# A change to a kernel

A Trainium2 kernel in raw Bass. Each change is traced through the code before it is run; then its result is given, and at the end why.

## The inputs

From the reference program:

~~~python
D_MODEL = 2048
BATCH = 1
SEQ = 512
DEPTH = 1
GRID_W = 64
CTX_LEN = 256
D_MIX = D_MODEL
D_FOURIER = D_MIX // 2
N_FOURIER_GROUPS = 4
FOURIER_GROUP = D_FOURIER // N_FOURIER_GROUPS
D_LRU = D_MIX - D_FOURIER
N_LRU_HEADS = 8
LRU_HEAD = D_LRU // N_LRU_HEADS
LRU_CONV = 4
LRU_C = 8.0
D_FF = 5632
FFN_CONV = 3
N_MOD = 6
EPS = 1e-6
POS_BASE = 10000.0
kernel_name = "hybrid_fourier_rglru_dit_block"
_drawn_inputs = setup_inputs
def setup_inputs(seed: int = 0) -> dict:
    key = jax.random.key(seed)
    ks = jax.random.split(key, 32)
    f32 = jnp.float32
    nrm = lambda k, shape, s: jax.random.normal(k, shape, f32) * s
    u = jax.random.uniform(ks[16], (DEPTH, 2, D_LRU), f32, 0.9, 0.999)
    a_base = u ** (1.0 / LRU_C)
    lam = jnp.log(a_base) - jnp.log1p(-a_base)
    return {
        "x": nrm(ks[0], (BATCH, SEQ, D_MODEL), 1.0),
        "c": nrm(ks[1], (BATCH, D_MODEL), 1.0),
        "ctx": nrm(ks[2], (BATCH, CTX_LEN, D_MODEL), 1.0),
        "c_ctx": nrm(ks[3], (D_MODEL,), 1.0),
        "w_ada": nrm(ks[4], (DEPTH, D_MODEL, N_MOD * D_MODEL), 0.5 * D_MODEL ** -0.5),
        "b_ada": nrm(ks[5], (DEPTH, N_MOD * D_MODEL), 0.01),
        "g_mix_pre": 1.0 + nrm(ks[6], (DEPTH, D_MODEL), 0.02),
        "g_mix_post": 1.0 + nrm(ks[7], (DEPTH, D_MODEL), 0.02),
        "g_ffn_pre": 1.0 + nrm(ks[8], (DEPTH, D_MODEL), 0.02),
        "g_ffn_post": 1.0 + nrm(ks[9], (DEPTH, D_MODEL), 0.02),
        "w_in": nrm(ks[10], (DEPTH, D_MODEL, D_FOURIER + 2 * D_LRU), D_MODEL ** -0.5),
        "conv_lru_w": nrm(ks[11], (DEPTH, LRU_CONV, D_LRU), LRU_CONV ** -0.5),
        "conv_lru_b": nrm(ks[12], (DEPTH, D_LRU), 0.01),
        "w_rec_gate": nrm(ks[13], (DEPTH, 2, N_LRU_HEADS, LRU_HEAD, LRU_HEAD), LRU_HEAD ** -0.5),
        "b_rec_gate": nrm(ks[14], (DEPTH, 2, D_LRU), 0.01),
        "w_in_gate": nrm(ks[15], (DEPTH, 2, N_LRU_HEADS, LRU_HEAD, LRU_HEAD), LRU_HEAD ** -0.5),
        "b_in_gate": nrm(ks[17], (DEPTH, 2, D_LRU), 0.01),
        "lru_lambda": lam,
        "w_fourier": nrm(ks[18], (DEPTH, N_FOURIER_GROUPS, FOURIER_GROUP, FOURIER_GROUP), FOURIER_GROUP ** -0.5),
        "b_fourier": nrm(ks[19], (DEPTH, D_FOURIER), 0.01),
        "w_out": nrm(ks[20], (DEPTH, D_MIX, D_MODEL), D_MIX ** -0.5),
        "w_up": nrm(ks[21], (DEPTH, D_MODEL, 2 * D_FF), D_MODEL ** -0.5),
        "conv_ffn_w": nrm(ks[22], (DEPTH, FFN_CONV, 2 * D_FF), FFN_CONV ** -0.5),
        "conv_ffn_b": nrm(ks[23], (DEPTH, 2 * D_FF), 0.01),
        "w_down": nrm(ks[24], (DEPTH, D_FF, D_MODEL), D_FF ** -0.5),
    }
def setup_inputs(seed=0):
    import zlib
    import numpy as np
    out = dict(_drawn_inputs(seed))
    spreads = {}
    factors = {'ctx': 5.817,
     'b_ada': 4.136,
     'g_mix_pre': 7.998,
     'g_mix_post': 8.0,
     'g_ffn_pre': 24.392,
     'g_ffn_post': 31.977,
     'conv_lru_b': 8.0,
     'b_rec_gate': 64.0,
     'b_in_gate': 64.0,
     'b_fourier': 64.0,
     'conv_ffn_b': 49.079}
    for name, (base, spread) in spreads.items():
        noise = np.random.default_rng([zlib.crc32(name.encode()), seed]).standard_normal(out[name].shape)
        drawn = base * np.exp(spread * noise) if base else spread * noise
        out[name] = __import__('jax').numpy.asarray(drawn.astype(out[name].dtype))
    for name, factor in factors.items():
        out[name] = (out[name] * factor).astype(out[name].dtype)
    return out
~~~

## The kernel

This version passes the check below. Parts that the changes do not touch are left out, as marked.

~~~python
from contextlib import ExitStack
import numpy as np
import concourse.bass as bass
from concourse import mybir
F32 = mybir.dt.float32
F32R = mybir.dt.float32r
ALU = mybir.AluOpType
ACT = mybir.ActivationFunctionType
ds = bass.ds
P = 128
D = 2048
KT = D // P
L = 512
# ... lines 14 to 31 left out
OUT_H = {}
for _m in range(4):
    OUT_H[_m] = (UF[-1] + 2 + _m, UF[-1] + 6 + _m)
for _m in range(4, KT):
    OUT_H[_m] = (UF[-1] + 10 + 2 * (_m - 4), UF[-1] + 11 + 2 * (_m - 4))
FIRST = 3
UP, DOWN = {}, {}
_n = OUT_H[KT - 1][1] + 1
FFN0 = _n
# ... lines 41 to 53 left out
H = L // 2
# ... lines 55 to 66 left out
LAST = [(_m, 0, L) for _m in range(4)] + [(_m, 0, H) for _m in range(4, KT)] + [(_m, H, L) for _m in range(4, KT)]
SPLIT = KT
DOWN_TILE = {DOWN[_c] + _u: KT * _c + 2 * _u + 2 for _c in range(NCH) for _u in range(KT // 2)}
COUNT = {}
for _n in range(UNITS):
    COUNT[_n] = _n + 1 - sum(_d <= _n for _d in DOWN_TILE)
AFTER_OUT = {0: (), 1: (), 2: (OUT_H[4][1],), 3: OUT_H[5]}
# ... lines 74 to 80 stand in the diff
ASLOTS = 3
ACOL = 1024
COLS = (0, 1, 2, 4, 3, 6, 7)
STRIPS = 5
EARLY = 8
STRIPS_AT = {OUT_H[4][1]: (0, 1)}
for _i in range(2, EARLY):
    STRIPS_AT[OUT_H[_i + 5][0]] = (_i,)
FFN_ADA = 5
ADA_RING = []
for _q in range(len(COLS) * KT):
# ... lines 92 to 98 stand in the diff
ADA_FREE = (0, 1, 2, 0, 3, 5, 6)
SUM_AFTER = {7: 2, 11: 3}
TAKE_AT = {8: 2, 12: 3}
ADA_OUT = (0, 0, 1, 2, 3, 3, 3, 4, 4, 4, 4, 3, 3, 3, 2, 0)
# ... lines 103 to 107 left out
for _name, _n in (("ones", P), ("ident", P), ("pick", 4), ("quarters", 4), ("cond", 2 * KT), ("b_ada", 6 * KT), ("g_mix_pre", KT), ("g_mix_post", KT),
# ... lines 109 to 120 left out
class Chain:
    def __init__(self, eng, sem):
        self.eng, self.sem, self.k = eng, sem, 0
    def step(self, ins):
        ins.then_inc(self.sem, 1)
# ... lines 126 to 128 left out
def build(nc, x1_d, x_t, ctx_t, par_d, late_d, stream, ada0, adabg, gates_d, tabs_d, wf_d, out_t):
    ctx = ExitStack()
    with ctx:
        def sem(name):
            return ctx.enter_context(nc.semaphore(name))
# ... lines 134 to 141 left out
        mod_x = sbuf(ctx, "mod_x", [P, 6 * KT])
# ... lines 143 to 148 left out
        late_raw, h_hi = twice(ctx, "late_raw", "h_hi", [P, KT, L])
        x0, h_lo = twice(ctx, "x0", "h_lo", [P, KT, L])
# ... lines 151 to 158 left out
        def tile(t, k, a=0, b=L):
            return t[:, ds(k * L + a, b - a)]
        ones, ident, pick, quarters = pcol("ones"), pcol("ident"), pcol("pick"), pcol("quarters")
        gain_x, gain_c, gain_y, gain_f, gain_d = (gain[:, KT * i:KT * i + KT] for i in range(5))
# ... lines 163 to 209 left out
        with ExitStack() as s:
            x1 = sbuf(s, "x1", [P, KT, L])
        t_raw, t_lo = twice(fin, "t_raw", "t_lo", [P, 4, 3 * H])
        t_hi = sbuf(fin, "t_hi", [P, 4, 3 * H], F32R)
# ... lines 214 to 216 left out
        acc = sbuf(fin, "acc", [P, KT * L])
        with ExitStack() as s:
            late_par = sbuf(s, "late_par", [P, NLATE])
            sq1 = sbuf(s, "sq1", [P, 2, L])
            ss1 = sbuf(s, "ss1", [P, L])
            ss_z = sbuf(s, "ss_z", [P, L])
# ... lines 223 to 240 left out
        def hi_unit(n):
# ... lines 242 to 244 left out
            return h_hi[:, 2 * i:2 * i + 2, :].rearrange("p k l -> p (k l)")
        def lo_unit(n):
# ... lines 247 to 249 left out
            return h_lo[:, 2 * i:2 * i + 2, :].rearrange("p k l -> p (k l)")
        def sums_of(n):
            if WSUM[n]:
                return sums1_raw[:, :], sums1_hi[:, :], sums1_lo[:, :]
# ... lines 254 to 259 stand in the diff
            return ada_raw0[:, :] if s == 0 else ada_raw12[:, s - 1, :]
        def sq_home(k):
            if k % 6 < 2:
                return sq0[:, k % 6, :]
            home = ada_raw0 if k % 6 < 4 else ada_acc0
# ... lines 265 to 267 left out
        def strip_raw(i):
            if i < EARLY:
                return acc[:, ds((12 + 2 * (i % 2)) * L, 2 * L)]
# ... lines 271 to 275 left out
        bank = [ctx.enter_context(nc.psum_tensor(f"bank{i}", [P, 512], F32)) for i in range(8)]
# ... lines 277 to 292 left out
        x_posed, sq_done, sq_added = sem("x_posed"), sem("sq_done"), sem("sq_added")
# ... lines 294 to 298 left out
        xz_added, diag_made, spread = sem("xz_added"), sem("diag_made"), sem("spread")
# ... lines 300 to 318 left out
        yc_rounded, yc_ready, y_copied = sem("yc_rounded"), sem("yc_ready"), sem("y_copied")
        h2_pre, h2_rounded, h2_ready = (sem(n) for n in ("h2_pre", "h2_rounded", "h2_ready"))
# ... lines 321 to 345 left out
        OUT_BANK = (0, 1, 3, 4)
# ... lines 347 to 349 left out
        def _(sp):
            def load_unit(n):
                if n >= UNITS - KEPT:
                    sp.wait_ge(*used(DOWN[NCH - 1] - 1))
                elif BEFORE[n] >= 0:
                    sp.wait_ge(*used(BEFORE[n]))
                sp.dma_start(raw_unit(n), stream[n]).then_inc(raw_sem(n)[0], 16)
            def load_a0(u):
                if u >= A0SLOTS:
                    sp.wait_ge(a0_used, u - A0SLOTS + 1)
                sp.dma_start(ada0_raw[:, u % A0SLOTS, :], ada0[u]).then_inc(a0_in[u % A0SLOTS], 16)
            sp.dma_start(x0[:, 0:4, :], x_t[:, 0:4, :]).then_inc(x_in[0], 16)
            sp.dma_start(pos0[:, :], late_d[:, NCONV:NLATE]).then_inc(pos_in, 16)
            sp.dma_start(par[:, :], par_d).then_inc(par_in, 16)
            for i in range(1, 4):
                sp.dma_start(x0[:, 4 * i:4 * i + 4, :], x_t[:, 4 * i:4 * i + 4, :]).then_inc(x_in[i], 16)
            for i in range(2):
                sp.dma_start(c0[:, 8 * i:8 * i + 8, :], ctx_t[:, 8 * i:8 * i + 8, :]).then_inc(c_in[i], 16)
# ... lines 368 to 373 left out
            for h in range(HEADS):
                if h > 0:
                    sp.wait_ge(gates_done, 2 * h)
                sp.dma_start(g_raw[:, :], gates_d[h]).then_inc(gate_in, 16)
                for n in range(SLOT0 + 4 * h + 4, SLOT0 + 4 * h + 8):
                    load_unit(n)
            def load_strip(i):
                if i > 1:
                    sp.wait_ge(strip_used, i - 1)
                sp.dma_start(strip_raw(i), adabg[STRIPS * KT + i]).then_inc(strip_in[i % 2], 16)
            def load_late_strips():
                sp.wait_ge(*used(OUT_H[KT - 1][1]))
                for i, half_of in enumerate((x0, late_raw)):
                    at = STRIPS * KT + EARLY + 4 * i
                    sp.dma_start(half_of[:, KT // 2:KT, :].rearrange("p (i k) l -> p i (k l)", k=2),
                                 adabg[at:at + 4].rearrange("i p c -> p i c")).then_inc(strip_late[i], 16)
            for n in range(SLOT0 + 4 * HEADS + 4, UNITS):
                load_unit(n)
                if n in STRIPS_AT:
                    if n == OUT_H[4][1]:
                        sp.wait_ge(yc_ready, KT)
                    for i in STRIPS_AT[n]:
                        load_strip(i)
                if n == FFN0 + 3:
# ... lines 398 to 404 stand in the diff
                sp.dma_start(half_of[:, KT // 2:KT, :], x1_d[:, 8 * i:8 * i + 8, :]).then_inc(x1_in_again, 16)
            for i in range(2 * KT):
                k, at = i % KT, i // KT * H
                if i < KT:
                    sp.wait_ge(out_pool, i + 1)
                else:
                    sp.wait_ge(out_ready, i - KT + 1)
                sp.dma_start(out_t[:, k, at:at + H], x1_back(k)[:, at:at + H]).then_inc(stored, 16)
            sp.wait_ge(stored, 16 * 2 * KT)
        @block.gpsimd
        def _(pool):
# ... lines 416 to 445 left out
            for i in range(4):
                pool.dma_start(x1[:, 4 * i:4 * i + 4, :], x_t[:, 4 * i:4 * i + 4, :]).then_inc(x1_in[i], 16)
# ... lines 448 to 450 left out
            for k in range(KT):
                pool.wait_ge(tail_scaled, k + 1)
                x = x1_back(k)[:, 0:H]
                nc.gpsimd.tensor_tensor(x, x, tile(acc, k, 0, H), ALU.add).then_inc(out_pool, 1)
        @block.scalar
        def _(act):
# ... lines 457 to 468 left out
            def square(dst, src, n, fewer=0):
                if n > 1:
                    act.wait_ge(sq_added, n - 1 + fewer)
                a.activation(dst, src, ACT.Square).then_inc(sq_done, 1)
            def std(b, rms):
                a.activation(rms, b[:, 0:rms.shape[-1]], ACT.Sqrt, bias=eps[:, :], scale=1.0 / D).then_inc(std_done, 1)
# ... lines 475 to 481 left out
            for k in range(KT):
                act.wait_ge(x_posed, k // 4 + 1)
                if k >= 12:
                    act.wait_ge(sq_added, 8 + 2 * ((k - 12) // 2))
                elif k >= 6:
                    act.wait_ge(sq_added, k - 5)
                a.activation(sq_home(k), x0[:, k, :], ACT.Square).then_inc(sq_done, 1)
            def square_c(k):
# ... lines 490 to 493 left out
                elif k > 1:
                    act.wait_ge(sq_added, KT - 2)
# ... lines 496 to 498 left out
            act.wait_ge(sq_added, KT)
# ... lines 500 to 510 left out
            def round_h(c):
                for k in range(2 * c, 2 * c + 2):
                    act.wait_ge(h_pre, 2 * k + 1)
                    a.activation(h_hi[:, k, :], x0[:, k, :], ACT.Identity, bias=mod_x[:, k:k + 1]).then_inc(h_rounded, 1)
                    act.wait_ge(h_pre, 2 * k + 2)
                    a.activation(hc_hi[:, k, :], c0[:, k, :], ACT.Identity, bias=mod_c[:, k:k + 1]).then_inc(h_rounded, 1)
# ... lines 517 to 527 left out
            def seeds(h):
                taps, bias = pcol("lru_conv_w", h * 4 + 2, 1), pcol("lru_conv_b", h, 1)
# ... lines 530 to 533 left out
                a.activation(xc[:, h % 2, C:C + L], bx[:, :], ACT.Identity, bias=bias, scale=taps).then_inc(xc_seed, 1)
                a.activation(xc[:, h % 2, 0:C], bc[:, 0:C], ACT.Identity, bias=bias, scale=taps).then_inc(xc_seed, 1)
            def sigmoids(h, d):
# ... lines 537 to 543 left out
                a.activation(lru_i[:, d, 0:C], bank[7][:, C:2 * C], ACT.Sigmoid, bias=bi).then_inc(gates_read, 1)
# ... lines 545 to 620 left out
            def round_yc(n):
# ... lines 622 to 624 left out
                a.activation(h_hi[:, n, :], src, ACT.Copy).then_inc(yc_rounded, 1)
# ... lines 626 to 678 left out
            def out_tile(m):
                act.wait_ge(*used(OUT_H[m][1]))
                b = bank[OUT_BANK[m % 4]]
                if m == KT - 1:
                    a.activation(tile(acc, m), b[:, :], ACT.Copy).then_inc(y_copied, 1)
                square(sq1[:, 0, :], b[:, :], KT + 2 * m)
                if m > 0:
                    act.wait_ge(sq_added, KT + 2 * m)
                a.activation(sq1[:, 1, :], b[:, :], ACT.Square, scale=gain_y[:, m:m + 1]).then_inc(sq_done, 1)
                if m < KT - 1:
                    a.activation(tile(acc, m), b[:, :], ACT.Copy).then_inc(y_copied, 1)
            act.wait_ge(yc_ready, KT)
            act.wait_ge(z_scale, 1)
            for m in range(KT):
                out_tile(m)
                hi(*AFTER_OUT[m])
            act.wait_ge(sums_y, 1)
            a.activation(tot[:, 4:8], bank[7][:, 0:4], ACT.Sqrt, bias=eps[:, :], scale=1.0 / D).then_inc(std_done, 1)
            act.wait_ge(x1_total, 1)
            a.activation(tot[:, 12:16], tot[:, 8:12], ACT.Sqrt, bias=eps[:, :], scale=1.0 / D).then_inc(std_done, 1)
# ... lines 699 to 706 stand in the diff
                    a.activation(ada_acc1[:, 0:2 * P], bank[2][:, 0:2 * P], ACT.Copy).then_inc(strip_copied, 1)
            def seed(src, dst, at, done):
                a.activation(dst, src, ACT.Identity, bias=lcol(late_par, "ffn_conv_b", at, 1),
                             scale=lcol(late_par, "ffn_conv_w", at * 3 + 1, 1)).then_inc(done, 1)
# ... lines 711 to 720 left out
            def seeds_of(n):
                if n > 1:
                    act.wait_ge(ffn_split, n - 1)
                if n < CH:
                    b = UP_BANK(n)
                    gate, value = bank[b[0]][:, :], bank[b[1]][:, :]
                    act.wait_ge(*used(FFN0 + 3 * FIRST + n if n < FIRST else UP[0, n] + 3))
# ... lines 728 to 739 left out
            for n in range(FIRST):
                u = FFN0 + 3 * FIRST + n
# ... lines 742 to 750 left out
            a.activation(first_of_two(h_hi[:, KT // 2:KT, :]), first_of_two(acc[:, KT // 2 * L:KT * L].rearrange("p (k l) -> p k l", l=L)),
# ... lines 752 to 755 left out
            def copy_first(n):
                act.wait_ge(*used(UP[n // CH, n % CH] + 2))
                act.wait_ge(conv_v, n)
                a.activation(up_sum[:, 0:H], bank[UP_BANK(n)[2]][:, 0:H], ACT.Copy).then_inc(first_copied, 1)
# ... lines 760 to 776 left out
            def tail_root(half):
                act.wait_ge(totals, half + 1)
                a.activation(tot[:, 2 * half:2 * half + 2], bank[4 + half][:, 0:2], ACT.Sqrt, bias=eps[:, :], scale=1.0 / D).then_inc(std_done, 1)
# ... lines 780 to 794 left out
        def _(pe):
# ... lines 796 to 803 left out
            for k in range(6):
                pe.wait_ge(sq_done, k + 1)
                t.matmul(bank[0][:, :], ones, sq_home(k), start=k == 0, stop=False).then_inc(sq_added, 1)
            for i in range(5):
                pe.wait_ge(sq_paired, i + 1)
                t.matmul(bank[0][:, :], ones, sq_home(7 + 2 * i), start=False, stop=i == 4).then_inc(sq_added, 2)
# ... lines 810 to 826 left out
            def add_c(k):
                pe.wait_ge(csq_done, k + 1)
                t.matmul(bank[1][:, 0:C], ones, csq_home(k), start=k == 0, stop=k == KT - 1).then_inc(csq_added, 1)
# ... lines 830 to 882 left out
            def half(out, n, which):
                pe.wait_ge(lo_done, n + 1)
                for j in range(8):
                    k = 8 * which + j
                    mm = three(out, *block_of(n, j), h_hi[:, k, :], h_lo[:, k, :], k == 0, k == KT - 1)
                mm.then_inc(unit_used, 1)
# ... lines 889 to 1013 left out
            def out_rest(*ks):
                for k in ks:
                    pe.wait_ge(yc_ready, k + 1)
                for m in range(4):
                    n = OUT_H[m][1]
                    pe.wait_ge(lo_done, n + 1)
                    for k in ks:
                        mm = three(bank[OUT_BANK[m]][:, :], *block_of(n, k - 8), h_hi[:, k, :], h_lo[:, k, :], False, k == KT - 1)
# ... lines 1022 to 1061 left out
                    mm = t.matmul(bank[2][32 * q:32 * q + 1, 0:256], csil[:, 2 * i:2 * i + 1], strip_raw(i)[:, 256 * q:256 * q + 256],
                                  start=i == 0, stop=i == KT - 1, tile_position=(0, 32 * q))
                mm.then_inc(strip_used, 1)
            def turn_strips():
                pe.wait_ge(strip_copied, 1)
# ... lines 1067 to 1092 stand in the diff
            token_sums(sq1[:, 1, :], bank[1], False, True).then_inc(sums_z, 1)
            pe.wait_ge(xz_added, KT)
            token_sums(ss_xz, bank[6], True, True).then_inc(sums_xz, 1)
# ... lines 1096 to 1103 stand in the diff
                    k = 4 * kg + j
                    pe.wait_ge(h2_ready, k + 1)
                    for pair in pairs:
                        b = UP_BANK(pair)
                        for i in range(2):
                            mm = three(bank[b[i]][:, :], *block_of(FFN0 + FIRST * kg + pair, 4 * i + j), h_hi[:, k, :], h_lo[:, k, :],
# ... lines 1110 to 1125 left out
            def four_tiles(n, kg, b, first, last):
                pe.wait_ge(lo_done, n + 1)
                for j in range(4):
                    k = 4 * kg + j
                    for i in range(2):
                        mm = three(bank[b[i]][:, :], *block_of(n, 4 * i + j), h_hi[:, k, :], h_lo[:, k, :], k == first, k == last)
                mm.then_inc(unit_used, 1)
            def seven_products(n, w, b):
# ... lines 1134 to 1141 left out
                for ab in range(2):
                    q = 2 * w + ab
                    k = KT // 2 + 2 * q
                    b11, b21 = ((h_hi[:, i, 0:H], h_lo[:, i, 0:H]) for i in (k, k + 1))
                    b22 = h_hi[:, k + 1, H:L], h_lo[:, k + 1, H:L]
                    t4 = t_hi[:, q, 2 * H:3 * H], t_lo[:, q, 2 * H:3 * H]
                    product(common[:, 0:H], block_of(n, ab), b11, q == 0, False)
# ... lines 1149 to 1191 left out
            for i, kg in enumerate((2, 3, 0, 1)):
# ... lines 1193 to 1199 left out
            def last_down(i, ks):
                m, a0, a1 = LAST[i]
                for k in ks:
                    mm = three(bank[m % 4][:, 0:a1 - a0], *block_of(DOWN[c] + m // 2, CH * (m % 2) + k), act_hi[:, k, a0:a1],
                               act_lo[:, k, a0:a1], k == 0, k == CH - 1)
                if k == CH - 1:
                    mm.then_inc(down_done, 1)
            def tail_totals(half):
                pe.wait_ge(sq_added, 3 * KT - 2 + (len(LAST) if half else SPLIT))
                for j in range(2):
                    at = half * H + P * j
# ... lines 1211 to 1217 stand in the diff
            for i in range(4):
                pe.wait_ge(lo_done, DOWN[c] + i // 2 + 1)
                last_down(i, range(CH - 1))
            pe.wait_ge(ffn_split, FT)
# ... lines 1222 to 1235 left out
        def _(dve):
            chain = Chain(dve, dve_chain)
            v = nc.vector
            def lo(*units):
                for n in units:
                    dve.wait_ge(hi_done, n + 1)
                    if n in WSUM:
                        v.tensor_tensor(lo_unit(n), raw_unit(n), hi_unit(n).bitcast(F32), ALU.subtract)
                        raw, high, low = sums_of(n)
                        v.tensor_tensor(low, raw, high.bitcast(F32), ALU.subtract).then_inc(lo_done, 1)
                    else:
                        v.tensor_tensor(lo_unit(n), raw_unit(n), hi_unit(n).bitcast(F32), ALU.subtract).then_inc(lo_done, 1)
            def add_square(ss, sq, n, first=False, fewer=0):
                dve.wait_ge(sq_done, n + 1)
                if first:
                    v.tensor_copy(ss, sq).then_inc(sq_added, 1)
                else:
                    dve.wait_ge(sq_added, n + fewer)
                    v.tensor_tensor(ss, ss, sq, ALU.add).then_inc(sq_added, 1)
# ... lines 1255 to 1259 left out
            def eat_ada(blocks):
                nonlocal eaten
                for _i in range(blocks):
# ... lines 1263 to 1266 left out
                    dst, scale = ada_acc(n), csil[:, 2 * k:2 * k + 1]
                    if k == 0:
                        if ADA_FREE[n]:
                            dve.wait_ge(ada_summed, ADA_FREE[n])
                        v.tensor_scalar(dst, ada_raw(s), scale, None, ALU.mult).then_inc(ada_eaten, 1)
                    else:
                        dve.wait_ge(ada_eaten, q)
                        v.scalar_tensor_tensor(dst, ada_raw(s), scale, dst, ALU.mult, ALU.add).then_inc(ada_eaten, 1)
                    eaten += 1
            def take_ada(n, b, col=0):
                dve.wait_ge(ada_summed, n + 1)
                at = 2 * KT + 8 * COLS[n]
                v.tensor_tensor(mod_x[:, at:at + 8], b[:, col:col + 8], pcol("b_ada", at, 8), ALU.add).then_inc(ada_read, 1)
# ... lines 1280 to 1298 left out
            def modulate(c):
# ... lines 1300 to 1309 left out
                for k in range(2 * c, 2 * c + 3):
# ... lines 1311 to 1315 left out
                    if k > 2 * c:
# ... lines 1317 to 1320 left out
                        v.scalar_tensor_tensor(hc_lo[:, j, :], c0[:, j, :], mod_c[:, j:j + 1], hc_hi[:, j, :].bitcast(F32),
                                               ALU.add, ALU.subtract).then_inc(h_ready, 1)
# ... lines 1323 to 1346 left out
            def convolve(h):
                bx, bc = ux_bank(h)
                dve.wait_ge(xc_seed, 2 * h + 2)
                for tap, off in ((0, -2), (1, -1), (3, 1)):
                    w = pcol("lru_conv_w", h * 4 + tap, 1)
                    for b, at, n in ((bx, C, L), (bc, 0, C)):
                        first, last = max(0, -off), min(n, n - off)
                        dst = xc[:, h % 2, at + first:at + last]
                        if tap:
                            chain.wait()
                        ins = v.scalar_tensor_tensor(dst, b[:, first + off:last + off], w, dst, ALU.mult, ALU.add)
                        if tap == 3 and at == 0:
                            ins.then_inc(xc_done, 1)
# ... lines 1360 to 1373 left out
            def finish_head(h):
                for d in range(2):
# ... lines 1376 to 1379 left out
                    if d == 0:
                        ins = v.tensor_tensor_scan(lru_u[:, d, :], lru_r[:, d, :], lru_i[:, d, :], 0.0, ALU.mult, ALU.add)
                    else:
# ... lines 1383 to 1386 left out
                        ins = v.tensor_tensor_scan(o, a, b, lru_u[:, d, 0:1], ALU.mult, ALU.add)
                    ins.then_inc(scan_done, 1)
# ... lines 1389 to 1393 left out
            def split_chan():
                dve.wait_ge(chan_hi_done, 1)
                v.tensor_tensor(chan_lo[:, :, :], chan_raw[:, :, :], chan_hi[:, :, :].bitcast(F32), ALU.subtract).then_inc(chan_lo_done, 1)
            def split_tok():
                dve.wait_ge(tok_hi_done, 1)
                v.tensor_tensor(tok_lo[:, :, :], tok_raw[:, :, :], tok_hi[:, :, :].bitcast(F32), ALU.subtract).then_inc(tok_lo_done, 1)
            def split_wf(g):
                dve.wait_ge(wf_hi_done, g + 1)
                v.tensor_tensor(wf_lo[:, :, :], wf_raw[:, :, :], wf_hi[:, :, :].bitcast(F32), ALU.subtract).then_inc(wf_lo_done, 1)
# ... lines 1403 to 1405 left out
            def fourier_input(n):
# ... lines 1407 to 1418 left out
                v.tensor_tensor(eo_lo[:, t, :, :], eo[:, :, :], eo_hi[:, t, :, :].bitcast(F32), ALU.subtract).then_inc(eo_split, 1)
            def split_m(g):
                for t in range(2):
                    dve.wait_ge(m_rounded, g * 2 + t + 1)
                    v.tensor_tensor(m_lo[:, t, :], bank[M_BANK[t]][:, :], m_hi[:, t, :].bitcast(F32), ALU.subtract).then_inc(m_split, 1)
            def split_p(g):
                for t in range(2):
                    dve.wait_ge(p_rounded, g * 2 + t + 1)
                    v.tensor_tensor(p_lo[:, t, :], bank[P_BANK[t]][:, :], p_hi[:, t, :].bitcast(F32), ALU.subtract).then_inc(p_split, 1)
            def read_nyq(g):
# ... lines 1429 to 1436 left out
                bias = pcol("b_fourier", g * 2, 2)
# ... lines 1438 to 1458 left out
            def split_yc(*tiles):
                for n in tiles:
                    src = tile(y_lru, n) if n < HEADS else tile(y_four, n - HEADS)
                    dve.wait_ge(yc_rounded, n + 1)
                    v.tensor_tensor(h_lo[:, n, :], src, h_hi[:, n, :].bitcast(F32), ALU.subtract).then_inc(yc_ready, 1)
# ... lines 1464 to 1466 left out
            for h in range(HEADS):
                n0 = SLOT0 + 4 * h
                dve.wait_ge(xc_round, h + 1)
                v.tensor_tensor(xc_lo[:, :], xc[:, h % 2, :], xc_hi[:, :].bitcast(F32), ALU.subtract).then_inc(xc_split, 1)
# ... lines 1471 to 1474 left out
                v.tensor_tensor(g_lo[:, :], g_raw[:, :], g_hi[:, :].bitcast(F32), ALU.subtract).then_inc(gate_lo, 1)
# ... lines 1476 to 1532 left out
            v.tensor_tensor(gain_y, mod_x[:, 2 * KT:3 * KT], pcol("g_mix_post"), ALU.mult).then_inc(z_scale, 1)
# ... lines 1534 to 1550 left out
            def place(i):
                dve.wait_ge(x1_in[i // 2], 16)
                v.tensor_tensor(*positions(x1, late_par, 2 * i, 2), ALU.add).then_inc(x_posed, 1)
            def cross(k):
                dve.wait_ge(y_copied, k + 1)
                dve.wait_ge(x_posed, 4 + k // 2 + 1)
                if k == 0:
                    v.scalar_tensor_tensor(ss_xz[:, :], tile(acc, k), gain_y[:, k:k + 1], x1[:, k, :],
                                           ALU.mult, ALU.mult).then_inc(xz_added, 1)
                else:
                    dve.wait_ge(xz_added, k)
                    chain.step(v.scalar_tensor_tensor(prod[:, :], tile(acc, k), gain_y[:, k:k + 1], x1[:, k, :], ALU.mult, ALU.mult))
# ... lines 1563 to 1566 left out
            for m in range(KT - 1):
                n = KT + 2 * m
                add_square(ss1[:, :], sq1[:, 0, :], n, first=m == 0)
                add_square(ss_z[:, :], sq1[:, 1, :], n + 1, first=m == 0)
                lo(*AFTER_OUT[m][:2])
# ... lines 1572 to 1578 left out
                lo(*AFTER_OUT[m][2:])
                if m in TAKE_AT:
                    take_ada(TAKE_AT[m], bank[5])
            dve.wait_ge(y_copied, KT)
            dve.wait_ge(x_posed, 12)
            dve.wait_ge(xz_added, KT - 1)
            chain.step(v.scalar_tensor_tensor(prod[:, :], tile(acc, KT - 1), gain_y[:, KT - 1:KT], x1[:, KT - 1, :], ALU.mult, ALU.mult))
            chain.wait()
            v.tensor_tensor(ss_xz[:, :], ss_xz[:, :], prod[:, :], ALU.add).then_inc(xz_added, 1)
            dve.wait_ge(ada_read, FFN_ADA - 1)
# ... lines 1589 to 1599 stand in the diff
            dve.wait_ge(sums_xz, 1)
            dve.wait_ge(sums_z, 1)
            chain.step(v.tensor_tensor(q, r1, bank[1][:, 0:4], ALU.mult))
            chain.wait()
# ... lines 1604 to 1606 left out
            chain.wait()
            v.tensor_tensor(q, q, tot[:, 0:4], ALU.add).then_inc(x1_total, 1)
            def residual(k):
                chain.step(v.scalar_tensor_tensor(tile(acc, k), tile(acc, k), gain_y[:, k:k + 1], bank[5][:, :], ALU.mult, ALU.mult))
# ... lines 1611 to 1620 stand in the diff
                turned_cols = bank[7][:, 8:16].rearrange("p (j q) -> p q j", j=2)
                new = mod_x[:, at:at + 8].rearrange("p (q j) -> p q j", j=2)
                bias = pcol("b_ada", at, 8).rearrange("p (q j) -> p q j", j=2)
                v.tensor_tensor(new, turned_cols, bias, ALU.add).then_inc(strip_read, 1)
                dve.wait_ge(strip_read, 1)
                chain.step(v.scalar_tensor_tensor(gain_f[:, half_k:KT], mod_x[:, at:at + 8], 1.0, pcol("g_ffn_pre", half_k, half_k),
                                                  ALU.add, ALU.mult))
            for k in range(KT):
                if k == 5:
# ... lines 1630 to 1642 stand in the diff
                                                  ALU.mult, ALU.add))
                chain.wait()
                v.scalar_tensor_tensor(dst[:, 0:L - 1], b[:, 1:L], lcol(late_par, "ffn_conv_w", at * 3 + 2, 1), dst[:, 0:L - 1],
                                       ALU.mult, ALU.add).then_inc(done, 1)
            def split_act(n, q):
                dve.wait_ge(ffn_round, n + 1)
                v.tensor_tensor(act_lo[:, q, :], cg[:, q % 2, :], act_hi[:, q, :].bitcast(F32), ALU.subtract).then_inc(ffn_split, 1)
            shifts = mod_x[:, 3 * KT + KT // 2:4 * KT]
            apart = small[:, 0:4]
            by_two = shifts.rearrange("p (q two) -> p q two", two=2)
            chain.step(v.tensor_tensor(apart, by_two[:, :, 1], by_two[:, :, 0], ALU.subtract))
            chain.wait()
            dve.wait_ge(x1_kept, 16 * 4)
            for q in range(4):
                k = KT // 2 + 2 * q
                a1, a2, b1, b2 = tile(acc, k, 0, H), tile(acc, k, H, L), tile(acc, k + 1, 0, H), tile(acc, k + 1, H, L)
                shift = shifts[:, 2 * q + 1:2 * q + 2]
                t2, t3, t4 = (t_raw[:, q, i * H:i * H + H] for i in range(3))
                chain.step(v.scalar_tensor_tensor(t3, b2, apart[:, q:q + 1], a2, ALU.add, ALU.subtract))
                chain.wait()
                chain.step(v.tensor_tensor(a2, a2, a1, ALU.subtract))
                chain.wait()
                chain.step(v.scalar_tensor_tensor(t2, b2, shift, a2, ALU.add, ALU.subtract))
                chain.wait()
                v.scalar_tensor_tensor(t4, b1, shift, t2, ALU.add, ALU.subtract).then_inc(t_made, 1)
            for q in range(4):
                dve.wait_ge(t_rounded, q + 1)
                v.tensor_tensor(t_lo[:, q, :], t_raw[:, q, :], t_hi[:, q, :].bitcast(F32), ALU.subtract).then_inc(t_ready, 1)
# ... lines 1671 to 1683 left out
            def sum_blocks(n):
# ... lines 1685 to 1700 left out
                v.tensor_tensor(r3, r2, s2, ALU.subtract).then_inc(blocks_summed, 1)
# ... lines 1702 to 1718 left out
            def add_down(c, m):
                dve.wait_ge(down_done, c * KT + m + 1)
                if c == 0:
                    v.tensor_copy(tile(acc, m), bank[4 + m % 4][:, :]).then_inc(down_added, 1)
                else:
                    v.tensor_tensor(tile(acc, m), tile(acc, m), bank[4 + m % 4][:, :], ALU.add).then_inc(down_added, 1)
# ... lines 1725 to 1734 left out
            v.tensor_tensor(first_of_two(h_lo[:, KT // 2:KT, :]), first_of_two(acc[:, KT // 2 * L:KT * L].rearrange("p (k l) -> p k l", l=L)),
                            first_of_two(h_hi[:, KT // 2:KT, :]).bitcast(F32), ALU.subtract).then_inc(t_ready, 1)
# ... lines 1737 to 1741 left out
            for c in range(1, NCH):
                for p in range(CH):
# ... lines 1744 to 1755 left out
                    if u + 5 in WSUM:
# ... lines 1757 to 1759 left out
                        lo(u + 5)
                    else:
                        lo(u + 5)
                        common_sums(n)
                        lo(u + 6)
                    if p == 0:
# ... lines 1766 to 1768 left out
                        lo(d + 3)
# ... lines 1770 to 1772 left out
                        for m in range(KT):
                            add_down(c - 1, m)
                            if m in (3, 5, 7, 9, 11):
                                lo(d + 4 + (m - 3) // 2)
# ... lines 1777 to 1780 left out
                        lo(d + 9)
            assert eaten == len(COLS) * KT
            chain.step(v.tensor_tensor(gain_d, mod_x[:, 5 * KT:6 * KT], pcol("g_ffn_post"), ALU.mult))
# ... lines 1784 to 1786 left out
            lo(DOWN[c] + 3)
            multiply(FT - 1)
            split_act(FT - 1, CH - 1)
            def add_last(i):
                m, a0, a1 = LAST[i]
                dve.wait_ge(down_done, c * KT + i + 1)
                v.tensor_tensor(tile(acc, m, a0, a1), tile(acc, m, a0, a1), bank[m % 4][:, 0:a1 - a0], ALU.add).then_inc(down_added, 1)
            def last_square(i):
                _, a0, a1 = LAST[i]
                add_square(ss2[:, a0:a1], cg[:, i % 2, 0:a1 - a0], i + 3 * KT, first=(i == 0), fewer=-2)
            def tail_factor(half):
                rms = tot[:, 2 * half:2 * half + 2]
                inverse_rms(4 + half, rms)
                for j in range(2):
                    at = half * H + P * j
                    ins = v.tensor_scalar(cv[:, at:at + P], ident, tot[:, 2 * half + j:2 * half + j + 1], None, ALU.mult)
# ... lines 1803 to 1809 stand in the diff
            for i in range(len(LAST)):
                add_last(i)
                if i > 0:
                    last_square(i - 1)
                if i < KEPT:
                    lo(DOWN[c] + 4 + i)
# ... lines 1816 to 1826 left out
            for k in range(KT):
                scale(1, (k,))
                dve.wait_ge(tail_scaled, KT + k + 1)
                x = x1_back(k)[:, H:L]
                v.tensor_tensor(x, x, tile(acc, k, H, L), ALU.add).then_inc(out_ready, 1)
def dft_tables():
# ... lines 1833 to 1840 left out
    for t, table in enumerate((np.cos(turn) * scale, np.sin(turn) * scale, np.cos(turn_tok), sines)):
# ... lines 1842 to 1880 left out
    both = np.stack([w_up[:FIRST], w_up[FT:FT + FIRST]]).reshape(2, FIRST, 2, P, 2, 4 * P)
# ... lines 1882 to 1931 left out
~~~

## The check

Each version is built for the chip and then run in the instruction-level simulator with its race detector on. The run must end, and the outputs must be finite and agree with the reference within bounds. A version can fail by a data race, a semaphore race, a deadlock, NaN or inf, wrong values, a read of memory that it has not written, or a refusal by the build. The simulator fills memory that was never written with NaN and refuses most reads of bytes that still belong to an earlier tile. The race detector takes semaphore waits and drains, with what follows from them, as order. Queue order serves between TensorE's matmuls and transposes, except in the row-tile case below; on another engine it does not order a compute instruction's write after an earlier compute instruction's read, whatever the distance. It also counts as data races, when nothing orders them, two engines on one PSUM bank and 32-partition quadrant, reads included; two matmuls from different row tiles of one tiling mode into one bank and quadrant; and two Pool instructions in which different Q7 cores both read or both write the same 16 partitions, the cores being counted from each operand's start partition. A wait on an engine's compute instruction covers its earlier compute instructions. Most reads of SBUF or PSUM bytes last written under another tensor's name are refused, padding included.

## Change 1, to the kernel above

~~~diff
--- before.py
+++ after.py
@@ -74,7 +74,7 @@
 for _m in range(4, KT):
     AFTER_OUT[_m] = (OUT_H[_m][0] + 4, OUT_H[_m][0] + 5)
 AFTER_OUT[KT - 2] = (FFN0, FFN0 + 1)
-AFTER_OUT[KT - 1] = (FFN0 + 2,)
+AFTER_OUT[KT - 1] = ()
 NADA = 8
 A0UNITS = KT // 2
 A0SLOTS = 12
@@ -92,7 +92,7 @@
     _s = _q % ASLOTS if _q < FFN_ADA * KT else 0
     _before = [_j for _j in range(_q) if ADA_RING[_j][0] == _s]
     ADA_RING.append((_s, len(_before) + 1, _before[-1] if _before else -1))
-AFTER_H2 = {1: (FFN0 + 3,), 3: (FFN0 + 4,), 5: (FFN0 + 5,), 7: (FFN0 + 6,), 8: (FFN0 + 7,), 11: (FFN0 + 8,), 12: (FFN0 + 9,), 14: (FFN0 + 10,),
+AFTER_H2 = {1: (FFN0 + 2,), 2: (FFN0 + 3,), 3: (FFN0 + 4,), 5: (FFN0 + 5,), 7: (FFN0 + 6,), 8: (FFN0 + 7,), 11: (FFN0 + 8,), 12: (FFN0 + 9,), 14: (FFN0 + 10,),
             15: (FFN0 + 11,)}
 CROSS_AT = ((), (), (), (), (0, 1), (2, 3), (4, 5), (6, 7), (8,), (9,), (10,), (11,), (12,), (13,), (14,), ())
 ADA_SLOT = (4, 4, 4, 4, 0, 4, 4, 4)
@@ -254,6 +254,8 @@
             return w_raw[:, SUMS0, 0:NSUM], w_hi[:, SUMS0, 0:NSUM], w_lo[:, SUMS0, 0:NSUM]
         def x1_back(k):
             return (late_raw if k < KT // 2 else x0)[:, KT // 2 + k % 8, :]
+        def halves_of_first(k):
+            return ((0, H), (H, L)) if k == 0 else ((0, L),)
         def first_of_two(x):
             return x.rearrange("p (q two) l -> p q two l", two=2)[:, :, 0, H:L]
         def ada_raw(s):
@@ -398,7 +400,7 @@
                     load_late_strips()
                 if n - FFN0 in (6, 8, 9, 11):
                     i = (6, 8, 9, 11).index(n - FFN0)
-                    sp.wait_ge(h2_pre, 4 * i + 4)
+                    sp.wait_ge(h2_pre, 4 * i + 5)
                     sp.dma_start(x1_d[:, 4 * i:4 * i + 4, :], x1[:, 4 * i:4 * i + 4, :]).then_inc(x1_kept, 16)
             sp.wait_ge(x1_kept, 16 * 4)
             for i, half_of in enumerate((late_raw, x0)):
@@ -699,8 +701,9 @@
             act.wait_ge(late_in, 16)
             for k in range(KT):
                 shift = mod_x[:, 3 * KT + k:3 * KT + k + 1]
-                act.wait_ge(h2_pre, k + 1)
-                a.activation(h_hi[:, k, :], tile(acc, k), ACT.Identity, bias=shift).then_inc(h2_rounded, 1)
+                for i, (a0, a1) in enumerate(halves_of_first(k)):
+                    act.wait_ge(h2_pre, k + 2 if k else 1 + i)
+                    a.activation(h_hi[:, k, a0:a1], tile(acc, k, a0, a1), ACT.Identity, bias=shift).then_inc(h2_rounded, 1)
                 hi(*AFTER_H2.get(k, ()))
                 if k == 3:
                     act.wait_ge(strip_used, KT)
@@ -1067,26 +1070,27 @@
                 for j in range(2):
                     mm = t.matmul(bank[7][:, 8 + 4 * j:12 + 4 * j], ada_acc1[:, P * j:P * j + P], quarters, start=True, stop=True)
                 mm.then_inc(strip_turned, 1)
+            def token_sums(ss, b, start, stop):
+                for j in range(4):
+                    mm = t.matmul(b[:, j:j + 1], ss[:, P * j:P * j + P], ones[:, 0:1], start=start and j == 0, stop=stop and j == 3)
+                return mm
             for m in range(4, KT):
                 pe.wait_ge(sq_done, KT + 2 * (m - 4) + 2)
                 pe.wait_ge(y_copied, m - 3)
-                for which in range(2):
-                    half(bank[OUT_BANK[m % 4]][:, :], OUT_H[m][which], which)
+                half(bank[OUT_BANK[m % 4]][:, :], OUT_H[m][0], 0)
+                if m == KT - 1:
+                    pe.wait_ge(sq_added, KT + 2 * m)
+                    token_sums(ss1, bank[7], True, False)
+                    pe.wait_ge(y_copied, m - 1)
+                    token_sums(ss_z, bank[1], True, False)
+                half(bank[OUT_BANK[m % 4]][:, :], OUT_H[m][1], 1)
                 if m < 4 + EARLY:
                     strip(m - 4)
                 if m in SUM_AFTER:
                     sum_ada(SUM_AFTER[m], bank[5])
-            def token_sums(ss, b, start, stop):
-                for j in range(4):
-                    mm = t.matmul(b[:, j:j + 1], ss[:, P * j:P * j + P], ones[:, 0:1], start=start and j == 0, stop=stop and j == 3)
-                return mm
-            def spread_tokens(diag, b):
-                t.matmul(b[:, :], ones, diag, start=True, stop=True).then_inc(spread, 1)
+            def spread_tokens(diag, b, a0=0, a1=L):
+                t.matmul(b[:, a0:a1], ones, diag[:, a0:a1], start=True, stop=True).then_inc(spread, 1)
             last = KT + 2 * KT
-            pe.wait_ge(sq_added, last - 2)
-            token_sums(ss1, bank[7], True, False)
-            pe.wait_ge(y_copied, KT - 1)
-            token_sums(ss_z, bank[1], True, False)
             pe.wait_ge(sq_done, last - 1)
             token_sums(sq1[:, 0, :], bank[7], False, True).then_inc(sums_y, 1)
             pe.wait_ge(sq_done, last)
@@ -1096,8 +1100,11 @@
             pe.wait_ge(ada_read, FFN_ADA - 1)
             pe.wait_ge(diag_made, 1)
             spread_tokens(ss1[:, :], bank[5])
-            pe.wait_ge(diag_made, 2)
-            spread_tokens(ss_z[:, :], bank[6])
+            for i, b in enumerate((bank[6], bank[4])):
+                pe.wait_ge(diag_made, 2 + i)
+                spread_tokens(ss_z[:, :], b, H * i, H * i + H)
+            pe.wait_ge(h2_pre, 1)
+            spread_tokens(ss_z[:, :], bank[6], H, L)
             def first_pairs(kg, pairs, which=range(4)):
                 pe.wait_ge(lo_done, FFN0 + FIRST * kg + pairs[-1] + 1)
                 for j in which:
@@ -1211,7 +1218,7 @@
                     mm = t.matmul(bank[4 + half][:, j:j + 1], ss2[:, at:at + P], ones[:, 0:1], start=True, stop=True)
                 mm.then_inc(totals, 1)
             def tail_spread(half):
-                pe.wait_ge(diag_made, 3 + half)
+                pe.wait_ge(diag_made, 4 + half)
                 t.matmul(bank[6 + half][:, 0:H], ones, cv[:, half * H:half * H + H], start=True, stop=True).then_inc(spread, 1)
             pe.wait_ge(ffn_split, FT - 1)
             pe.wait_ge(sum_v, FT - 1 - CH)
@@ -1589,11 +1596,10 @@
             half_k = KT // 2
             chain.step(v.scalar_tensor_tensor(gain_f[:, 0:half_k], mod_x[:, 4 * KT:4 * KT + half_k], 1.0, pcol("g_ffn_pre", 0, half_k),
                                               ALU.add, ALU.mult))
-            def diagonal(dst, col):
-                for j in range(4):
+            def diagonal(dst, col, blocks=range(4)):
+                for j in blocks:
                     ins = v.tensor_scalar(dst[:, P * j:P * j + P], ident, tot[:, col + j:col + j + 1], None, ALU.mult)
                 ins.then_inc(diag_made, 1)
-            lo(FFN0 + 2)
             inverse_rms(2, tot[:, 4:8])
             q, r1 = tot[:, 8:12], tot[:, 4:8]
             diagonal(ss1, 4)
@@ -1611,10 +1617,10 @@
                 chain.wait()
                 chain.step(v.tensor_tensor(x1[:, k, :], x1[:, k, :], tile(acc, k), ALU.add))
             inverse_rms(3, tot[:, 12:16])
-            diagonal(ss_z, 12)
+            diagonal(ss_z, 12, range(2))
+            diagonal(ss_z, 12, range(2, 4))
             dve.wait_ge(spread, 1)
             residual(0)
-            dve.wait_ge(spread, 2)
             def take_strips():
                 at = 2 * KT + 8 * STRIPS
                 dve.wait_ge(strip_turned, 1)
@@ -1630,13 +1636,19 @@
                     take_strips()
                     take_ada(4, bank[7], 16)
                 chain.wait()
-                v.scalar_tensor_tensor(tile(acc, k), x1[:, k, :], gain_f[:, k:k + 1], bank[6][:, :],
-                                       ALU.mult, ALU.mult).then_inc(h2_pre, 1)
-                if k + 1 < KT:
+                for i, (a0, a1) in enumerate(halves_of_first(k)):
+                    dve.wait_ge(spread, 2 + i if k == 0 else 4)
+                    v.scalar_tensor_tensor(tile(acc, k, a0, a1), x1[:, k, a0:a1], gain_f[:, k:k + 1], bank[4 if i else 6][:, a0:a1],
+                                           ALU.mult, ALU.mult).then_inc(h2_pre, 1)
+                if 0 < k < KT - 1:
                     residual(k + 1)
-                dve.wait_ge(h2_rounded, k + 1)
-                v.scalar_tensor_tensor(h_lo[:, k, :], tile(acc, k), mod_x[:, 3 * KT + k:3 * KT + k + 1],
-                                       h_hi[:, k, :].bitcast(F32), ALU.add, ALU.subtract).then_inc(h2_ready, 1)
+                for i, (a0, a1) in enumerate(halves_of_first(k)):
+                    dve.wait_ge(h2_rounded, k + 2 if k else 1 + i)
+                    ins = v.scalar_tensor_tensor(h_lo[:, k, a0:a1], tile(acc, k, a0, a1), mod_x[:, 3 * KT + k:3 * KT + k + 1],
+                                                 h_hi[:, k, a0:a1].bitcast(F32), ALU.add, ALU.subtract)
+                ins.then_inc(h2_ready, 1)
+                if k == 0:
+                    residual(1)
                 lo(*AFTER_H2.get(k, ()))
             def convolve_ffn(b, dst, at, done):
                 chain.step(v.scalar_tensor_tensor(dst[:, 1:L], b[:, 0:L - 1], lcol(late_par, "ffn_conv_w", at * 3, 1), dst[:, 1:L],
@@ -1803,7 +1815,7 @@
                 ins.then_inc(diag_made, 1)
             def scale(half, ks):
                 at = half * H
-                dve.wait_ge(spread, 3 + half)
+                dve.wait_ge(spread, 5 + half)
                 for k in ks:
                     piece = tile(acc, k, at, at + H)
                     v.scalar_tensor_tensor(piece, piece, gain_d[:, k:k + 1], bank[6 + half][:, 0:H], ALU.mult, ALU.mult).then_inc(tail_scaled, 1)
~~~

### Trace

**Step 1. Hunks in order.**
- `AFTER_OUT[KT - 1] = ()`: unit FFN0+2 leaves ACT's output loop.
- `AFTER_H2`: FFN0+2 goes to k=1 and FFN0+3 moves from k=1 to k=2.
- `halves_of_first(k)`: (0,256),(256,512) for k=0, otherwise (0,512).
- SP: the `h2_pre` threshold before each x1_d store becomes 4i+5.
- ACT: tile 0 is rounded into `h_hi` in two pieces; waits are k+2, or 1+i for k=0.
- PE: the token sums of ss1 (bank 7) and ss_z (bank 1) move between the halves of m=15. The ss_z spread splits over bank 6 [0:H], bank 4 [H:L], then bank 6 [H:L].
- `tail_spread` waits `diag_made` 4+half.
- DVE: `diagonal` takes blocks, `lo(FFN0 + 2)` goes, and ss_z's diagonal is made in two parts.
- DVE h2 loop: k=0 is halved, residual(1) comes later, and the `spread` waits change.
- `scale` waits `spread` 5+half.

**Step 2. Order of the weight units.** Does hi/lo stay in unit order on both engines? ACT does FFN0, FFN0+1 after m=14, nothing after m=15, then +2 at k=1, +3 at k=2, +4 at k=3, +5 at k=5. The DVE loop over m ends at 14, where AFTER_OUT gives FFN0, FFN0+1; its h2 loop calls `lo(*AFTER_H2.get(k, ()))` with the same table. Units ascend without a gap, so `hi_done >= n+1` and `lo_done >= n+1` keep their meaning.

**Step 3. Can PE block on the later FFN0+2?** `first_pairs(0, pairs)` waits for `lo_done` up to FFN0+3 when pair 2 is included. That lo comes at the end of DVE's k=1. DVE there needs `spread` 4 and `h2_rounded` 3. PE issues spread 4 before `first_pairs`, and ACT needs only `h2_pre`. Waits on PE work behind the spreads first appear later: ACT at k=3 (`strip_used`, KT) and DVE at k=5 (`strip_turned`), both past FFN0+2 and +3. Nothing printed closes a cycle. The first_pairs calls themselves are left out.

**Step 4. Token sums inside m=15.** PE finishes half 0 into bank 4 and waits `sq_added >= KT+2*15` = 46. DVE reaches 46 with the two add_squares of m=14, which need ACT's squares of m=14, which need used(OUT_H[14][1]), already issued by PE. Before them DVE did AFTER_OUT[13], units OUT_H[15][0] and [1], and those were required by the old order too. DVE's CROSS_AT work and FFN0 units for m=14 follow the increment, so they cannot hold it. ACT's second square for m=14 waits `sq_added` KT+28+..., at most 45, which DVE supplies. No cycle.

**Step 5. Is ss1 final, and is bank 1 free?** At 46 both sums hold tiles 0 to 14, as at the old `last - 2` = 46. Bank 1 held m=13 (13%4=1). ACT's copy of m=13 is increment 14 of `y_copied`, and the new wait is m-1 = 14. For m=13 the squares precede the copy, and the wait covers earlier ACT instructions. The old wait of 15 was stricter than needed.

**Step 6. Do the open groups damage each other?** Bank 7 starts at j=0, columns 0:4; bank 1 likewise; bank 4 holds the open out group. The Trainium skill's PSUM page says that a first matmul clears bits over its own 2 KiB bank and written quadrants only. Half 1 then writes bank 4 alone. For m=15, `m < 4 + EARLY` (12) is false and 15 is not in SUM_AFTER, so nothing touches banks 1 or 7 before the closing sums with start=False. `three(...)` on bank 4 continues with k=8 and start False. The sums remain right.

**Step 7. Bank 4 as a spread target.** Has ACT finished reading tile 15? PE waited `sq_done >= 48` before the last ss_z sum. For m=15 ACT copies first and squares afterwards, so 48 covers copy and both squares. The write to bank 4 is ordered after them.

**Step 8. spread and diag_made by hand.** diag_made: 1 from ss1, 2 from blocks 0,1, 3 from blocks 2,3, then 4 and 5 in the tail; `tail_spread` waits 4+half. spread: 1 bank 5; 2 bank 6 [0:256]; 3 bank 4 [256:512]; 4 bank 6 [256:512]; 5, 6 in the tail, and `scale` waits 5+half. All agree. The diagonal rewrites ss_z after `dve.wait_ge(sums_z, 1)`, whose matmul follows PE's moved read of ss_z. ss1's diagonal follows std_done through sums_y; inverse_rms's own wait is left out, but its input is ACT's root and it stood there before. The removed lo supplied only a wait on ACT's earlier hi, which a wait on that root also covers.

**Step 9. Bank collisions among the spreads.** DVE at k=0, i=0 waits spread 2 and reads bank 6 [0:256]. PE may then be writing bank 4, another bank. The fourth spread writes bank 6 and stands behind `pe.wait_ge(h2_pre, 1)`, the completion of that read. DVE meanwhile reads bank 4 [256:512] after spread 3. For k≥1, spread 4 precedes the full read of bank 6.

Does the second start=True in bank 6 spoil columns 0:256? It clears bits and leaves the data, by the same PSUM page, and no later matmul accumulates there before the reads. `turn_strips` similarly makes two start=True writes to bank 7, both read afterwards. Data are intact.

Who writes bank 4 next? `first_pairs`, if UP_BANK names it, waits `h2_ready >= 1`, which comes after DVE's i=1 read.

**Step 10. h2 counts.** DVE k=0 gives h2_pre 1 and 2; tile k gives k+2; k=15 gives 17. ACT waits 1, 2, then 3 for k=1 up to 17. h2_rounded follows the same numbers, and DVE waits 1, 2, 3, ... 17. h2_ready rises once per k, on the second piece for k=0, so PE's k+1 stays right and covers the first piece. SP stores tiles 4i..4i+3 after h2_pre 5, 9, 13, 17, which are tiles 3, 7, 11, 15: exact. Units after the first three SP stops: +7 needed at k=8 against stop k=3; +9 at k=12 against stop k=7; +10 at k=14 against stop k=11; the fourth stands behind +11, the last unit in `AFTER_H2`. No stall loop.

**Step 11. residual and same-engine order.** residual(0) precedes the loop, residual(1) ends k=0, then k=1..14 issue 2..15, and k=15 none. Each tile occurs once. `chain.wait()` heads each k, before x1[:, k] is read. residual(1) touches acc tile 1 and x1 tile 1, apart from ACT's reads of tile 0. Reading acc tile 0 for h_lo follows h2_rounded, which implies h2_pre. ACT's read of acc [0:256] and DVE's write of [256:512] are disjoint. h_hi and h_lo overwrite the y operands only after spread 2, later than every out matmul on PE.

**Step 12. Operands.** Each STT has one PSUM input and SBUF ones; bank slices and acc slices both have 256 columns; `token_sums` is now defined before its use. `halves_of_first` is visible to all blocks. Outputs to `h_hi` keep their dtype.

**Step 13. Weighing.** No printed line fails. The riskiest new access is the fourth spread into bank 6 beside DVE's read of it, closed by `pe.wait_ge(h2_pre, 1)`; bank 4's reuse is closed by `sq_done` 48 and `h2_ready`. The remaining risk is an unseen wait on h2_pre, h2_rounded or spread, or an unseen first_pairs order. The forecast is a pass.

Verdict before the run: it passes the check (chance of passing: 87 in 100).

### Result

The version passed the check.

## Why change 1 passed

A near version failed with a data race:

~~~text
PsumBankConflict: PSUM bank conflict (core 0): DVE READ(bank6) and the earlier PE WRITE(bank6) both use PSUM bank 6, partitions 0-31, and nothing orders them: the earlier instruction is PE instruction #3206 and engine DVE is only synchronized with PE instructions through #3205.
Prior Instruction I-7047 :  PE Matmult wait:S[diag_made]>=3 out=[dt.float32@bank6_set+256:[[512, 128], [1, 256]]] in=[dt.float32@ss_z_set+256:[[512, 128], [1, 256]], dt.float32@par_set:[[552, 128], [1, 128]]] start_tensor_calc=True stop_tensor_calc=True tile_size=(128, 128) tile_position=(0, 0)  update:S[spread]++1
[cut]
~~~

From that version to this one:

~~~diff
--- before.py
+++ after.py
@@ -702,6 +702,6 @@
             for k in range(KT):
                 shift = mod_x[:, 3 * KT + k:3 * KT + k + 1]
-                for a0, a1 in halves_of_first(k):
-                    act.wait_ge(h2_pre, k + (a1 + H) // L + (k > 0))
+                for i, (a0, a1) in enumerate(halves_of_first(k)):
+                    act.wait_ge(h2_pre, k + 2 if k else 1 + i)
                     a.activation(h_hi[:, k, a0:a1], tile(acc, k, a0, a1), ACT.Identity, bias=shift).then_inc(h2_rounded, 1)
                 hi(*AFTER_H2.get(k, ()))
@@ -1101,7 +1101,9 @@
             pe.wait_ge(diag_made, 1)
             spread_tokens(ss1[:, :], bank[5])
-            for i in range(2):
+            for i, b in enumerate((bank[6], bank[4])):
                 pe.wait_ge(diag_made, 2 + i)
-                spread_tokens(ss_z[:, :], bank[6], H * i, H * i + H)
+                spread_tokens(ss_z[:, :], b, H * i, H * i + H)
+            pe.wait_ge(h2_pre, 1)
+            spread_tokens(ss_z[:, :], bank[6], H, L)
             def first_pairs(kg, pairs, which=range(4)):
                 pe.wait_ge(lo_done, FFN0 + FIRST * kg + pairs[-1] + 1)
@@ -1636,6 +1638,6 @@
                 chain.wait()
                 for i, (a0, a1) in enumerate(halves_of_first(k)):
-                    dve.wait_ge(spread, 2 + i if k == 0 else 3)
-                    v.scalar_tensor_tensor(tile(acc, k, a0, a1), x1[:, k, a0:a1], gain_f[:, k:k + 1], bank[6][:, a0:a1],
+                    dve.wait_ge(spread, 2 + i if k == 0 else 4)
+                    v.scalar_tensor_tensor(tile(acc, k, a0, a1), x1[:, k, a0:a1], gain_f[:, k:k + 1], bank[4 if i else 6][:, a0:a1],
                                            ALU.mult, ALU.mult).then_inc(h2_pre, 1)
                 if 0 < k < KT - 1:
@@ -1814,5 +1816,5 @@
             def scale(half, ks):
                 at = half * H
-                dve.wait_ge(spread, 4 + half)
+                dve.wait_ge(spread, 5 + half)
                 for k in ks:
                     piece = tile(acc, k, at, at + H)
~~~

The weakest place is PSUM bank 6. At k = 0, DVE reads bank 6 [0:256] after `spread` 2, while PE still has columns 256 to 511 to produce. This version first sends that second half to bank 4, through `for i, b in enumerate((bank[6], bank[4])):`. DVE reads it there after `spread` 3, with `bank[4 if i else 6]`. Only behind `pe.wait_ge(h2_pre, 1)`, which the completed first read raises, does PE write `spread_tokens(ss_z[:, :], bank[6], H, L)`. DVE's reads for k ≥ 1 wait for `spread` 4.

The near version wrote both halves into bank 6 behind `diag_made` 2 and 3 only. Its message names I-7047, a PE matmul with `S[diag_made]>=3` and output `bank6_set+256`, against a DVE read of bank 6, with DVE synchronised only through the matmul before it (#3205 against #3206). That is the second half against, likely, the read of the first half at k = 0, which waited only for `spread` 2.

Disjoint columns do not help. The deciding rule is that two engines may not be on one PSUM bank and quadrant unordered. The check and the message state it. The Trainium skill's PSUM page also reports wrong data and error 1004 on trn2 when such accesses overlap. The near version on a chip: not run.

Bank 4 is free by then: `pe.wait_ge(sq_done, last)` waits for 48, and tile 15's copy precedes its squares.

The trace in hindsight. The forecast was right. Step 9 decided it: it put the fourth spread behind `h2_pre` 1 and kept PE and DVE on different banks until then. Step 7 closed bank 4's reuse.

Step 12 is false at "Each STT has one PSUM input": the `h_lo` instruction reads `tile(acc, ...)`, a `mod_x` column and `h_hi`, so it has none. The h2 product and the residual have one each, so legality stands. The "256 columns" in the same step holds only for the two pieces of tile 0; for k ≥ 1 the bank and acc slices both have 512, so they still match. Step 4's bound of 45 holds; the actual wait of the second square for m = 14 is 16 + 28 = 44. The other counts recompute.

Step 3 and the bank 4 remark in step 9 rest on unprinted `first_pairs` calls and `UP_BANK`; step 8 rests on the unprinted body of `inverse_rms`. The pass settles these for the simulator only.

To carry over. When one spread into a PSUM bank is cut into column pieces so that another engine can start early, check that each later piece goes to another bank or waits for the completed read of the earlier piece; disjoint columns are not enough.
